# A change to a kernel

A Trainium2 kernel in raw Bass for eight cores. Each change is traced through the code before it is run; then its result is given, and at the end why.

## The inputs

From the reference program:

~~~python
D_MODEL = 1024
BATCH = 1
SEQ = 1024
DEPTH = 1
CHUNK = 64
PLE_DIM = 256
EPS = 1e-6
A_HEADS = 8
A_HEAD_DIM = 64
A_WIDTH = A_HEADS * A_HEAD_DIM
A_LOOKBACK = 8
A_BAND = A_LOOKBACK + 1
REL_CLIP = 128
N_REL = 2 * REL_CLIP + 1
B_HEADS = 4
B_KEY_DIM = 128
B_VAL_DIM = 128
B_QK_WIDTH = B_HEADS * B_KEY_DIM
B_V_WIDTH = B_HEADS * B_VAL_DIM
CONV_WIDTH = 4
B_CONV_CH = 2 * B_QK_WIDTH + B_V_WIDTH
D_FF = ((8 * D_MODEL // 3 + 255) // 256) * 256
N_BRANCH = 2
SPLIT_A = 3 * A_WIDTH
SPLIT_CONV = SPLIT_A + B_CONV_CH
SPLIT_Z = SPLIT_CONV + B_V_WIDTH
SPLIT_BETA = SPLIT_Z + B_HEADS
SPLIT_DECAY = SPLIT_BETA + B_HEADS
D_IN = SPLIT_DECAY + N_BRANCH * D_MODEL
kernel_name = "hybrid_chunked_attn_gated_deltanet_block"
_drawn_inputs = setup_inputs
def setup_inputs(seed: int = 0) -> dict:
    key = jax.random.key(seed)
    ks = jax.random.split(key, 24)
    f32 = jnp.float32
    def nrm(k, shape, scale):
        return jax.random.normal(k, shape, f32) * scale
    def gain(k, shape):
        return 1.0 + 0.1 * jax.random.normal(k, shape, f32)
    x = jax.random.normal(ks[0], (BATCH, SEQ, D_MODEL), f32)
    p = jax.random.normal(ks[1], (DEPTH, BATCH, SEQ, PLE_DIM), f32)
    g_mix = gain(ks[2], (DEPTH, D_MODEL))
    w_in = nrm(ks[3], (DEPTH, D_MODEL, D_IN), D_MODEL ** -0.5)
    conv_w = nrm(ks[4], (DEPTH, CONV_WIDTH, B_CONV_CH), CONV_WIDTH ** -0.5)
    a_log = jnp.log(jax.random.uniform(ks[5], (DEPTH, B_HEADS), f32, 1.0, 16.0))
    dt = jnp.exp(jax.random.uniform(ks[6], (DEPTH, B_HEADS), f32,
                                    np.log(1e-3), np.log(1e-1)))
    dt_bias = dt + jnp.log(-jnp.expm1(-dt))
    rel_bias = nrm(ks[7], (DEPTH, A_HEADS, N_REL), 0.1)
    w_onorm = gain(ks[8], (DEPTH, B_VAL_DIM))
    w_branch_a = nrm(ks[9], (DEPTH, A_WIDTH, D_MODEL), A_WIDTH ** -0.5)
    w_branch_b = nrm(ks[10], (DEPTH, B_V_WIDTH, D_MODEL), B_V_WIDTH ** -0.5)
    w_out = nrm(ks[11], (DEPTH, D_MODEL, D_MODEL), D_MODEL ** -0.5)
    g_ffn = gain(ks[12], (DEPTH, D_MODEL))
    w_gate_up = nrm(ks[13], (DEPTH, D_MODEL, 2 * D_FF), D_MODEL ** -0.5)
    w_down = nrm(ks[14], (DEPTH, D_FF, D_MODEL), D_FF ** -0.5)
    g_ple = gain(ks[15], (DEPTH, D_MODEL))
    w_ple_gate = nrm(ks[16], (DEPTH, D_MODEL, D_MODEL), D_MODEL ** -0.5)
    w_ple_proj = nrm(ks[17], (DEPTH, PLE_DIM, D_MODEL), PLE_DIM ** -0.5)
    g_final = gain(ks[18], (D_MODEL,))
    return {"x": x, "p": p, "g_mix": g_mix, "w_in": w_in, "conv_w": conv_w,
            "a_log": a_log, "dt_bias": dt_bias, "rel_bias": rel_bias, "w_onorm": w_onorm,
            "w_branch_a": w_branch_a, "w_branch_b": w_branch_b, "w_out": w_out,
            "g_ffn": g_ffn, "w_gate_up": w_gate_up, "w_down": w_down,
            "g_ple": g_ple, "w_ple_gate": w_ple_gate, "w_ple_proj": w_ple_proj,
            "g_final": g_final}
def setup_inputs(seed=0):
    import zlib
    import numpy as np
    out = dict(_drawn_inputs(seed))
    spreads = {}
    factors = {'rel_bias': 8.0, 'g_ple': 3.601}
    for name, (base, spread) in spreads.items():
        noise = np.random.default_rng([zlib.crc32(name.encode()), seed]).standard_normal(out[name].shape)
        drawn = base * np.exp(spread * noise) if base else spread * noise
        out[name] = __import__('jax').numpy.asarray(drawn.astype(out[name].dtype))
    for name, factor in factors.items():
        out[name] = (out[name] * factor).astype(out[name].dtype)
    return out
~~~

## The kernel

This version passes the check below. Parts that the changes do not touch are left out, as marked.

~~~python
import numpy as np
import concourse.bass as bass
from concourse import mybir
from contextlib import ExitStack
CORES, P, D = 8, 128, 1024
S = 1024
KT = D // P
HALF = KT // 2
TILES = S // P
OWN = S - P
A_HEADS, A_DIM, LOOKBACK, REL_CLIP, CHUNK = 8, 64, 8, 128, 64
PAIRS = A_HEADS // 2
WINDOW = 5 * P
OLD = S - WINDOW
HALFW = WINDOW // 2
VALUE_TILES = WINDOW // P
BANK = 512
# ... lines 18 to 37 left out
class Job:
    def __init__(self, kind, pieces, tokens=None, feature=None):
        self.kind, self.pieces, self.tokens, self.feature = kind, pieces, tokens, feature
        self.width = BANK if tokens is None else tokens[1] - tokens[0]
# ... lines 42 to 67 left out
Z_JOB = next(j for j, job in enumerate(JOBS) if job.kind == "z")
# ... lines 69 to 101 left out
VALUE_JOBS = [j for j, job in enumerate(JOBS) if job.kind == "value"]
# ... lines 103 to 109 left out
for _name, _i in _order:
    _b = job_of(_name).pieces[_i][0]
    _ends_block, _ends_job = _last_use[_b] == (_name, _i), _i == len(job_of(_name).pieces) - 1
    if _ends_block or _ends_job:
        _count += 1
        MARKED.add((_name, _i))
# ... lines 116 to 149 left out
    last = before(w_slot, n)[0]
# ... lines 151 to 160 left out
LAST_OLD = max(j for j, job in enumerate(JOBS) if job.tokens is not None and job.tokens[0] < OLD)
# ... lines 162 to 170 left out
ATTENTION_SLOTS = A_HEADS + 2
# ... lines 172 to 194 left out
CONV_JOBS = [j for j, job in enumerate(JOBS) if job.kind == "conv"]
LAST_THIRD = {JOBS[j].feature: n for n, j in enumerate(CONV_JOBS) if JOBS[j].tokens[1] == S}
CONV_FEATURES = [JOBS[j].feature for j, job in enumerate(JOBS)
# ... lines 198 to 205 left out
def end_of(j):
    return next((n for n, js in enumerate(ENDED) if j in js), -1)
# ... lines 208 to 214 left out
def stages():
    at = {}
# ... lines 217 to 228 left out
    for h, step in enumerate(HEAD_STEPS):
# ... lines 230 to 258 left out
    for r in range(ROUNDS):
        put(r0 - (1 if r else 2) + 2 * r, "spread", r)
        for n, name in enumerate(("n32", "u32", "n64", "u64")):
# ... lines 262 to 269 left out
    last = c0 + 3 * (TILES - 1)
# ... lines 271 to 273 left out
    for n, step in enumerate((c0 + 10, c0 + 16, last + 3, ATTENTION0 - 1)):
        put(step, "bias", n)
# ... lines 276 to 285 left out
def count_before(name, step, place):
    return sum(1 for n in range(step + 1) for at, (what, _) in enumerate(STAGES[n])
# ... lines 288 to 309 left out
def hybrid_block(nc, x_t, x_own, p_t, blocks, consts_d, params_d, gains_d, bias_d, out_d, gc_rows):
    f32, f32r = mybir.dt.float32, mybir.dt.float32r
    ALU, ACT, AX = mybir.AluOpType, mybir.ActivationFunctionType, mybir.AxisListType
    ctx = ExitStack()
    with ctx:
# ... lines 315 to 319 left out
        h_new = at("h_new", [P, 2, KT, WINDOW], f32r, 24 * K)
# ... lines 321 to 333 left out
        ka = at("ka", [P, PAIRS, WINDOW], f32, 8 * K)
        qa = at("qa", [P, PAIRS, P], f32, 18 * K)
# ... lines 336 to 354 left out
        bias = at("bias", [P, A_HEADS, WINDOW], f32, 128 * K)
        gate_sb = at("gate_sb", [P, 2 * D], f32, 148 * K)
        z_sb = at("z_sb", [P, BANK], f32, 156 * K)
        z_unit = at("z_unit", [P, BANK], f32, 158 * K)
        sc = [at(f"sc{n}", [P, WINDOW], f32, 96 * K + 2560 * n) for n in range(2)]
        pr = [at("pr0", [P, WINDOW], f32, 101 * K), at("pr1", [P, WINDOW], f32, 118 * K)]
        prT = [at("prT0", [P, WINDOW], f32, 118 * K + 2560), at("prT1", [P, WINDOW], f32, 114 * K)]
        y_tok = [at(f"y_tok{n}", [P, BANK], f32, (124 + 2 * n) * K) for n in range(2)]
# ... lines 363 to 365 left out
        prod = [at(f"prod{n}", [P, BANK], f32, (96 + 2 * n) * K) for n in range(2)]
# ... lines 367 to 370 left out
        gains = [at(f"gain{n}", [P, D], f32, o * K) for n, o in enumerate((144, 0, 4))]
        xg = at("xg", [P, D], f32, 140 * K)
        sig = [at(f"sig{n}", [P, BANK], f32, (144 + 2 * n) * K) for n in range(2)]
# ... lines 374 to 389 left out
        nmax, row_sum, r_sum = tiny("nmax", 2), tiny("row_sum", 4), tiny("r_sum", 2)
# ... lines 391 to 395 left out
        raw += [at(f"raw{RAW + s}", [P, 1024], f32, o * K) for s, o in enumerate((128, 132, 136, 8, 12, 124, 114, 118))]
# ... lines 397 to 399 left out
        def w_part(n, a):
            s = w_slot(n)
            if s < EARLY_W:
                return w_early[s][a][:, :]
            if s < EARLY_W + MID_W:
                s -= EARLY_W
                return h_new[:, a, 2 * s:2 * s + 2, 0:BANK]
            if s == OLD_W:
                return w_old[a][:, :]
            return w_late[s - EARLY_W - MID_W][a][:, :]
        def w_columns(n, a, part):
            w = w_part(n, a)
            return w[:, part, :] if EARLY_W <= w_slot(n) < EARLY_W + MID_W else w[:, part * BANK:(part + 1) * BANK]
        def raw_block(n):
            r = raw[raw_slot(n)][:, :]
            return r.rearrange("p (k n) -> p k n", k=2) if EARLY_W <= w_slot(n) < EARLY_W + MID_W else r
        ident = consts[:, C_IDENT:C_IDENT + P]
        ones = consts[:, C_ONES:C_ONES + P]
        cum = consts[:, C_CUM:C_CUM + P]
        decay_mask = consts[:, C_MASK:C_MASK + P]
        onorm = consts[:, C_ONORM:C_ONORM + P]
# ... lines 421 to 428 stand in the diff
        banks = [*acc, pair_a[:, 0:BANK], pair_a[:, BANK:2 * BANK], *one, pair_b[:, BANK:2 * BANK]]
        def by_head(bank):
            return bank.rearrange("p (h i) -> p h i", i=P)
        def blocks_of(bank, n):
            return bank.rearrange("p (m i) -> p m i", i=n)
        tok_ps, kk_ps = by_head(one2[:, :]), by_head(pair_b[:, :])
        turn_ps, state_ps = by_head(one[0]), by_head(one[1])
        kq_ps, q_ps = by_head(pair_b[:, 0:BANK]), by_head(pair_b[:, BANK:2 * BANK])
        n32_ps = [blocks_of(pair_a[:, n * BANK:n * BANK + BANK // 2], SUB) for n in range(2)]
        u32_ps = [blocks_of(pair_a[:, n * BANK + BANK // 2:(n + 1) * BANK], SUB) for n in range(2)]
        n64_ps = u64_ps = blocks_of(pair_b[:, 0:BANK], 64)
        def sem(name):
            return ctx.enter_context(nc.semaphore(name))
        def sems(names):
            return [sem(n) for n in names.split()]
        params_loaded, consts_loaded, own_loaded, p_loaded, out_stored = sems(
            "params_loaded consts_loaded own_loaded p_loaded out_stored")
        x_loaded = [sem(f"x_loaded{k}") for k in range(KT)]
        raw_loaded = [sem(f"raw_loaded{s}") for s in range(RAW + len(MORE_AT) + len(ONCE_AT))]
        mask_loaded = [sem(f"mask_loaded{s}") for s in range(2)]
        gain_loaded = [sem(f"gain_loaded{n}") for n in range(3)]
        gcb_loaded = [sem(f"gcb_loaded{s}") for s in range(2)]
        bias_loaded = [sem(f"bias_loaded{n}") for n in range(A_HEADS // 2)]
        gc_stored = sem("gc_stored")
        hi_made, lo_made, multiplied, emptied_dve, emptied_act = sems(
            "hi_made lo_made multiplied emptied_dve emptied_act")
        h_hi_made, h_lo_made, sq_act, sq_added, sum_ready, rstd_made, rows_made, cols_ready, cols_read = sems(
            "h_hi_made h_lo_made sq_act sq_added sum_ready rstd_made rows_made cols_ready cols_read")
        wg_zeroed, wg_hi, wg_made, g8_ready = sems("wg_zeroed wg_hi wg_made g8_ready")
        rate_made, decay_in, decay_ln, g_made, gc_ready, gc_read, gct_ready, gct_made, gc_done, gdiff_made = sems(
            "rate_made decay_in decay_ln g_made gc_ready gc_read gct_ready gct_made gc_done gdiff_made")
        tap_made, conv_made, silu_made = sems("tap_made conv_made silu_made")
        tok_ready, kk_ready, squares_made, ss_made, r_made, cb_made, dec_made, kdec_made, aT_made, diag_made, ck_made = sems(
            "tok_ready kk_ready squares_made ss_made r_made cb_made dec_made kdec_made aT_made diag_made ck_made")
        tt_made, inv_made, spread_made, spread_pool, t64_made, n32_ready, ns32_made, u32_ready, t32_made, n64_ready, ns64_made, u64_ready, tt_final = sems(
            "tt_made inv_made spread_made spread_pool t64_made n32_ready ns32_made u32_ready t32_made n64_ready ns64_made u64_ready tt_final")
        v_ready, vtok_made, ks_ready, R_made, tr_ready, w_made, ds_ready, kept_made, state_made = sems(
            "v_ready vtok_made ks_ready R_made tr_ready w_made ds_ready kept_made state_made")
        kq_ready, q_made, pT_made, qs_ready, oq_made, gamq_made, o_made, o_inv_made, o_normed, yb_made = sems(
            "kq_ready q_made pT_made qs_ready oq_made gamq_made o_made o_inv_made o_normed yb_made")
        sc_ready, sc_read, max_made, pr_made, prT_ready, prT_made, oa_ready, ya_made = sems(
            "sc_ready sc_read max_made pr_made prT_ready prT_made oa_ready ya_made")
        yT_ready, yT_hi, yT_lo, merged_made, mT_ready, mT_hi, mT_lo = sems(
            "yT_ready yT_hi yT_lo merged_made mT_ready mT_hi mT_lo")
        x_made, x_sq, xg_made, hT_ready, hT_hi, hT_lo, rstdx_made = sems(
            "x_made x_sq xg_made hT_ready hT_hi hT_lo rstdx_made")
        sil_made, hid_made, hidT_ready, hidT_hi, hidT_lo, p_hi, p_lo, sig_made, out_act, out_dve, merge_read, gate_made, z_made, quarter_ready = sems(
            "sil_made hid_made hidT_ready hidT_hi hidT_lo p_hi p_lo sig_made out_act out_dve merge_read gate_made z_made quarter_ready")
        def lo_wait(eng, n):
            eng.wait_ge(lo_made, n + 1)
        def make_hi(act, n):
            act.wait_ge(raw_loaded[raw_slot(n)], 16 * (RAW_BEFORE[n][1] + 1))
            if W_BEFORE[n] is not None:
                act.wait_ge(multiplied, mark_before(n))
            nc.scalar.activation(w_part(n, 0), raw_block(n), ACT.Copy).then_inc(hi_made, 1)
        def make_lo(dve, n):
            dve.wait_ge(hi_made, n + 1)
            nc.vector.tensor_tensor(w_part(n, 1), raw_block(n), w_part(n, 0).bitcast(f32), ALU.subtract).then_inc(lo_made, 1)
        class Ahead:
            def __init__(self, make):
                self.make, self.next = make, 0
            def to(self, last):
                while self.next <= min(last, N_BLOCKS - 1):
                    self.make(self.next)
                    self.next += 1
# ... lines 494 to 503 left out
        def tile_of(t):
            return slice(t * P, (t + 1) * P)
        def window(tokens):
            return slice(tokens[0] - OLD, tokens[1] - OLD)
        def half_of(c):
            return slice(c * BANK, (c + 1) * BANK)
# ... lines 510 to 515 left out
        def mats(r):
            return slice(ROUND * r, ROUND * (r + 1))
        def quarter(n):
            return slice(SUB * n, SUB * (n + 1))
# ... lines 520 to 523 left out
        LOWER, UPPER = slice(0, 64), slice(64, P)
        block = ctx.enter_context(nc.Block())
        @block.sync
        def _(sp):
# ... lines 528 to 533 left out
            for n in RAW_ORDER:
                last = RAW_BEFORE[n][0]
                if n in MORE_AT:
# ... lines 537 to 539 left out
                    else:
                        sp.wait_ge(sc_read, (4, 4, 5, A_HEADS, A_HEADS)[s])
# ... lines 542 to 562 left out
        def _(pool):
# ... lines 564 to 567 left out
            def add_gc(h):
                src = gc_rows.rearrange("(t h) i -> h t i", h=B_HEADS)[h].unsqueeze(0).to_broadcast([P, TILES, P])
                pool.wait_ge(mask_loaded[h % 2], 16 * (h // 2 + 1))
                pool.dma_start(gcb[h % 2][:, :, :], src, accum_op=ALU.add).then_inc(gcb_loaded[h % 2], 16)
# ... lines 572 to 608 left out
        def _(act):
# ... lines 610 to 639 left out
            A(rstd[:, :], pair_b[:, :], ACT.Ln, bias=eps_col, scale=1.0 / D)
# ... lines 641 to 663 left out
            for step in range(ATTENTION0):
# ... lines 665 to 667 left out
                for name, n in STAGES[step]:
# ... lines 669 to 678 left out
                    if name == "decay":
# ... lines 680 to 685 left out
                        A(lb[:, :], sp_a[:, :], ACT.Ln, bias=1.0)
                        A(sp_b[:, :], sp_b[:, :], ACT.Ln, bias=1.0).then_inc(decay_ln, 1)
                    if name == "cum":
                        log_exp()
                        act.wait_ge(gc_ready, 1)
                        A(gc_sb[:, :], one[1][:, 0:MATS], ACT.Copy).then_inc(gc_read, 1)
                        A(neg_gc[:, :], one[1][:, 0:MATS], ACT.Copy, scale=-1.0)
                        A(gam[:, :], one[1][:, 0:MATS], ACT.Exp).then_inc(gc_read, 1)
                        A(g_end[:, :], one[1][:, MATS:2 * MATS], ACT.Exp).then_inc(gc_read, 1)
# ... lines 695 to 705 left out
                    if name == "norm":
                        log_exp()
                        act.wait_ge(ss_made, n + 1)
                        A(of_head(ln_ss, n), of_head(ss, n), ACT.Ln, bias=eps_col)
# ... lines 710 to 712 left out
                    if name == "prep":
# ... lines 714 to 717 left out
                        A(dec7[:, n, :], gcb[n % 2][:, own, :], ACT.Exp, bias=col(neg_gc, own, n))
                        for t in range(TILES):
                            last = A(gcb[n % 2][:, t, :], gcb[n % 2][:, t, :], ACT.Exp, bias=col(c_b, t, n))
# ... lines 721 to 745 left out
                    if name == "n64":
                        act.wait_ge(n64_ready, n + 1)
                        A(Ns64[UPPER, :, :], n64_ps[UPPER, :, :], ACT.Copy).then_inc(ns64_made, 1)
                    if name == "u64":
                        act.wait_ge(u64_ready, n + 1)
                        A(aT_all[LOWER, mats(n), UPPER], u64_ps[LOWER, :, :], ACT.Copy).then_inc(tt_final, 1)
# ... lines 752 to 761 left out
                    if name == "kq":
# ... lines 763 to 766 left out
                        A(ln_q[:, :], ssq[:, :], ACT.Ln, bias=eps_col)
# ... lines 768 to 775 left out
                    if name == "bias":
                        act.wait_ge(tr_ready, (3, 5, TILES, TILES)[n])
                        if n == A_HEADS // 2 - 1:
                            act.wait_ge(ds_ready, TILES - 1)
                        two = slice(2 * n, 2 * n + 2)
                        act.dma_start(bias[:, two, :], bias_d[:, two, :]).then_inc(bias_loaded[n], 16)
                    if name == "osum":
                        act.wait_ge(o_made, 1)
                        log_exp()
                        square_sums(o_sb, oq, sso)
                        A(ln_o[:, :], sso[:, :], ACT.Ln, bias=eps_col, scale=1.0 / B_DIM)
# ... lines 787 to 796 left out
            for u in range(ATTENTION_SLOTS):
                if u < A_HEADS:
                    act.wait_ge(max_made, u + 1)
                    if u >= 2:
                        act.wait_ge(prT_ready, u - 1)
                    A(pr[u % 2][:, :], sc[u % 2][:, :], ACT.Exp, bias=nmax[:, u % 2:u % 2 + 1],
                      accum_out=row_sum[:, u % 4:u % 4 + 1]).then_inc(pr_made, 1)
                if u == A_HEADS - 1:
                    act.wait_ge(yT_ready, 1)
                    A(yT[1][0][:, :, :], by_head(pair_a[:, half_of(1)]), ACT.Copy).then_inc(yT_hi, 1)
                if 1 <= u <= A_HEADS:
                    act.wait_ge(prT_ready, u)
                    if u >= 3:
                        act.wait_ge(oa_ready, u - 2)
                    A(prT[1 - u % 2][:, :], pair_b[:, 0:WINDOW], ACT.Copy).then_inc(prT_made, 1)
                if u == 2:
                    A(z_unit[:, :], z_unit[:, :], ACT.Ln, bias=1.0)
# ... lines 814 to 822 left out
            act.wait_ge(sc_read, A_HEADS)
# ... lines 824 to 826 left out
            act.wait_ge(prT_ready, A_HEADS)
# ... lines 828 to 834 left out
            A(yT[0][0][:, :, :], by_head(pair_a[:, half_of(0)]), ACT.Copy).then_inc(yT_hi, 1)
# ... lines 836 to 845 left out
            def squares(n, c):
# ... lines 847 to 850 left out
                if c == 0:
                    A(ss_eps[:, n:n + 1], ssx[:, 2 * n:2 * n + 1], ACT.Identity, bias=eps_col, scale=1.0 / D)
                    act.drain()
            def own_rstd(n):
                A(ln_x[:, n:n + 1], ssx[:, 2 * n + 1:2 * n + 2], ACT.Ln, bias=ss_eps[:, n:n + 1], scale=1.0 / D)
# ... lines 856 to 858 left out
            round_half(hT[0], 0, pair_a[:, half_of(0)], hT_ready, 1, hT_hi)
            squares(0, 0)
            ahead.to(makeable(last_block(("out", 0))))
            round_half(hT[0], 1, pair_a[:, half_of(1)], hT_ready, 2, hT_hi)
# ... lines 863 to 868 left out
            for i in range(GROUPS + 1):
# ... lines 870 to 875 left out
                if i >= 1:
# ... lines 877 to 880 left out
                    A(hidT[v % 2][0][:, :, :], one[v % 2][:, 0:GROUP].rearrange("p (k n) -> p k n", k=2), ACT.Copy
# ... lines 882 to 885 left out
            round_half(hT[0], 0, one[0][:, :], hT_ready, 3, hT_hi)
            ahead.to(last_block(("ple", 1), HALF))
            round_half(hT[0], 1, one[1][:, :], hT_ready, 4, hT_hi)
# ... lines 889 to 895 left out
            def quarter_of(q):
                return slice(BANK + q * GROUP, BANK + (q + 1) * GROUP)
# ... lines 898 to 904 left out
            A(ss_eps[:, 2:3], ssx[:, 4:5], ACT.Identity, bias=eps_col, scale=1.0 / D)
            job_done(act, ("ple", 1))
            A(sig[1][:, GROUP:], one[0][:, 0:GROUP], ACT.Sigmoid, scale=rstd_x[:, 1:2]).then_inc(sig_made, 1)
# ... lines 908 to 910 left out
            A(ss_eps[:, 3:4], ssx[:, 5:6], ACT.Identity, bias=ss_eps[:, 2:3], scale=1.0 / D)
# ... lines 912 to 916 left out
            A(ln_x[:, 2:3], ssx[:, 6:7], ACT.Ln, bias=ss_eps[:, 3:4], scale=1.0 / D)
# ... lines 918 to 923 left out
        def _(dve):
            V = nc.vector
            TTs, STT, TS = V.tensor_tensor, V.scalar_tensor_tensor, V.tensor_scalar
# ... lines 927 to 933 left out
            def add_squares(n):
# ... lines 935 to 937 left out
                TTs(sq[a][:, :], sq[a][:, :], sq[b][:, :], ALU.add).then_inc(sq_added, 1)
            ahead.to(0)
            for k in range(KT):
                gain = params[:, P_GMIX + k:P_GMIX + k + 1]
                dve.wait_ge(h_hi_made, 2 * k + 1)
                STT(h_old[1][:, k, :], x_sb[:, k, 0:OLD], gain, h_old[0][:, k, :].bitcast(f32), ALU.mult, ALU.subtract
                    ).then_inc(h_lo_made, 1)
                dve.wait_ge(h_hi_made, 2 * k + 2)
                STT(h_new[:, 1, k, :], x_sb[:, k, OLD:S], gain, h_new[:, 0, k, :].bitcast(f32), ALU.mult, ALU.subtract
# ... lines 947 to 952 left out
            def taps(buf, f):
# ... lines 954 to 956 left out
                for s in range(1, CONV):
                    if s > 1:
                        dve.drain()
                    last = STT(dst, moved(buf, s), tap(f, CONV - 1 - s), dst, ALU.mult, ALU.add)
                return last
            def taps_of_query(dst, src, f):
                dve.drain()
                last = TS(dst, src[:, Q_COLS - P:], tap(f, CONV - 1), None, ALU.mult)
                for s in range(1, CONV):
                    dve.drain()
                    last = STT(dst, src[:, Q_COLS - P - s:Q_COLS - s], tap(f, CONV - 1 - s), dst, ALU.mult, ALU.add)
                return last
            def empty(j):
# ... lines 970 to 975 left out
                elif job.kind == "key":
                    TTs(ka[:, f, window(job.tokens)], src, norm, ALU.mult).then_inc(emptied_dve, 1)
                else:
# ... lines 979 to 983 left out
                    else:
                        dst = qa[:, f, :]
                    V.tensor_copy(dst, more)
                    dve.drain()
                    TTs(dst, src, dst, ALU.add).then_inc(emptied_dve, 1)
                    if job.kind == "query":
                        dve.drain()
                        TTs(dst, dst, norm, ALU.mult)
            def finish_query(j):
                f = JOBS[j].feature
                dve.drain()
                TTs(cq[:, :], cq[:, :], rstd[:, S - Q_COLS:S], ALU.mult)
                taps_of_query(qb[:, f - FEATS, :], cq[:, :], f).then_inc(conv_made, 1)
            dve.wait_ge(rstd_made, 1)
            for buf in convin:
                V.memset(buf[:, 0:PAD], 0.0)
            empty(0)
            dve.wait_ge(g8_ready, 1)
            TTs(bd_rows[:, :], one2[0:16, :], rstd[0:16, :], ALU.mult).then_inc(rows_made, 1)
# ... lines 1003 to 1013 stand in the diff
            raw_d = gates8[:, :].rearrange("p (t c) -> p t c", c=8)[:, :, 4:8]
            g4 = g_log[:, :].rearrange("p (t c) -> p t c", c=4)
            b4 = beta[:, :].rearrange("p (t c) -> p t c", c=4)
            for step in range(ATTENTION0):
                if step < RECURSION0:
                    ahead.to(weights_by(step - 1))
                for name, n in STAGES[step]:
                    if name == "decay":
                        dve.wait_ge(cols_ready, 1)
                        V.tensor_copy(gates8[:, :], one[0][:, 0:64])
                        V.tensor_copy(rstd_tok[:, :], one[0][:, 64:104])
                        TS(neg_own[:, :], one[0][:, 96:104], -1.0, None, ALU.mult).then_inc(cols_read, 1)
                        dve.drain()
                        bias4 = params[:, P_DTB:P_DTB + 4].unsqueeze(1).to_broadcast([P, TILES, 4])
                        TTs(raw_d, raw_d, bias4, ALU.add)
                        dve.drain()
                        TS(g4, raw_d, 0.0, None, ALU.max)
                        TS(b4, raw_d, -1.0, None, ALU.mult)
                        dve.drain()
# ... lines 1033 to 1035 left out
                    if name == "rates":
                        dve.wait_ge(decay_ln, 1)
                        TS(beta[:, :], sp_a[:, :], 1.0, None, ALU.add)
                        TTs(g_log[:, :], g_log[:, :], sp_b[:, :], ALU.add)
# ... lines 1040 to 1043 left out
                        STT(g4, g4, -1.0, per_head, ALU.mult, ALU.mult).then_inc(g_made, 1)
                    if name == "ends":
                        dve.wait_ge(gc_read, 3)
                        TTs(gdiff[:, :], one[1][:, MATS:2 * MATS], gc_sb[:, :], ALU.subtract).then_inc(gdiff_made, 1)
                        TS(ngam[:, :], gam[:, :], -1.0, None, ALU.mult)
                        dve.drain()
                        STT(lb[:, :], gc_sb[:, :], -1.0, lb[:, :], ALU.mult, ALU.subtract)
                    if name == "ss":
                        dve.wait_ge(squares_made, n + 1)
                        V.tensor_reduce(of_head(ss, n), squared[:, :, :], AX.X, ALU.add).then_inc(ss_made, 1)
# ... lines 1054 to 1087 left out
                    if name == "ks":
# ... lines 1089 to 1091 left out
                        for h in range(B_HEADS):
                            last = STT(R[:, h, :], state_ps[:, h, :], col(ngam, n, h), kvb[:, n, h, :],
                                       ALU.mult, ALU.add)
# ... lines 1095 to 1098 left out
                    if name == "ds":
# ... lines 1100 to 1103 left out
                        elif n < TILES - 1:
                            dve.wait_ge(kept_made, n)
                            TTs(state[:, :, :], kept[:, :, :], state_ps, ALU.add).then_inc(state_made, 1)
                    if name == "pq":
                        dve.wait_ge(q_made, 1)
                        TS(rq[:, :], rq[:, :], B_DIM ** -0.5, None, ALU.mult)
                        for h in range(B_HEADS):
                            last = STT(pT[:, h, :], kq_ps[:, h, :], col(rk, TILES - 1, h), dec7[:, h, :],
# ... lines 1112 to 1115 left out
                    if name == "osum":
                        dve.wait_ge(oq_made, 1)
                        for h in range(B_HEADS):
                            last = STT(o_sb[:, h, :], state_ps[:, h, :], rq[:, h:h + 1], oq[:, h, :], ALU.mult, ALU.add)
                        last.then_inc(o_made, 1)
                    if name == "onorm":
                        dve.wait_ge(o_inv_made, 1)
                        for h in range(B_HEADS):
                            last = STT(o_sb[:, h, :], o_sb[:, h, :], ro[:, h:h + 1], onorm, ALU.mult, ALU.mult)
                        last.then_inc(o_normed, 1)
                    if name == "score":
                        biased(0)
                for j in ENDED[step - 1] if step else ():
                    if JOBS[j].kind == "conv_q":
                        finish_query(j)
                ahead.to(weights_by(step - 1))
                for j in ENDED[step]:
                    if not EMPTIED_BY_ACT[j]:
                        empty(j)
            def gated_b(c):
                job_done(dve, ("branch_b", c))
                dve.wait_ge(gate_made, c + 1)
                TTs(prod[c][:, :], acc[c][:, :], gate_sb[:, half_of(2 + c)], ALU.mult).then_inc(merge_read, 1)
            for u in range(ATTENTION_SLOTS):
                if u + 1 < A_HEADS:
                    biased(u + 1)
                if u == ATTENTION_SLOTS - 1:
                    gated_b(0)
                if u >= 2:
                    v = u - 2
# ... lines 1146 to 1152 stand in the diff
                    TTs(z_sb[:, :], z_sb[:, :], z_unit[:, :], ALU.mult)
                    dve.drain()
                    TTs(y_tok[1][:, :], o_sb[:, :, :].rearrange("p h n -> p (h n)"), z_sb[:, :], ALU.mult
                        ).then_inc(yb_made, 1)
                if u == A_HEADS - 1:
                    dve.wait_ge(yT_hi, 1)
                    TTs(yT[1][1][:, :, :], by_head(pair_a[:, half_of(1)]), yT[1][0][:, :, :].bitcast(f32), ALU.subtract
                        ).then_inc(yT_lo, 1)
                if u < ATTENTION_SLOTS - 1:
                    ahead.to(weights_by(ATTENTION0 + u - 1))
            def lo_half(dst, c, src, rounded, count, made):
                dve.wait_ge(rounded, count)
                TTs(dst[1][:, 4 * c:4 * c + 4, :], by_head(src), dst[0][:, 4 * c:4 * c + 4, :].bitcast(f32),
                    ALU.subtract).then_inc(made, 1)
            ahead.to(FIRST_LATE - 2)
            dve.wait_ge(yT_hi, 2)
            TTs(yT[0][1][:, :, :], by_head(pair_a[:, half_of(0)]), yT[0][0][:, :, :].bitcast(f32), ALU.subtract
                ).then_inc(yT_lo, 1)
            gated_b(1)
            ahead.to(makeable(last_block(("branch_b", 0))))
            for c in range(2):
                job_done(dve, ("branch_a", c))
                dve.wait_ge(gate_made, 3 + c)
                TTs(gate_sb[:, half_of(c)], one[c][:, :], gate_sb[:, half_of(c)], ALU.mult)
                dve.drain()
                TTs(merged[:, half_of(c)], prod[c][:, :], gate_sb[:, half_of(c)], ALU.add).then_inc(merged_made, 1)
# ... lines 1179 to 1181 left out
            def residual(c, src, gain):
                TTs(x_res[:, half_of(c)], x_res[:, half_of(c)], src, ALU.add).then_inc(x_made, 1)
# ... lines 1184 to 1190 left out
            for c in range(2):
                job_done(dve, ("out", c))
                residual(c, acc[c][:, :], 0)
                if c == 0:
                    ahead.to(makeable(last_block(("out", 0), HALF)))
                    lo_half(hT, 0, pair_a[:, half_of(0)], hT_hi, 1, hT_lo)
            ahead.to(makeable(last_block(("out", 1), HALF)))
            lo_half(hT, 1, pair_a[:, half_of(1)], hT_hi, 2, hT_lo)
# ... lines 1199 to 1202 left out
            for i in range(GROUPS + 1):
                if i < GROUPS:
# ... lines 1205 to 1208 left out
                    STT(hid[i % 2][:, :], acc[i % 2][:, GROUP:2 * GROUP], rstd_x[:, 0:1], sil[i % 2][:, :],
                        ALU.mult, ALU.mult).then_inc(hid_made, 1)
                if i >= 1:
                    v = i - 1
                    dve.wait_ge(hidT_hi, v + 1)
                    TTs(hidT[v % 2][1][:, :, :], one[v % 2][:, 0:GROUP].rearrange("p (k n) -> p k n", k=2),
# ... lines 1215 to 1224 left out
            lo_half(hT, 0, one[0][:, :], hT_hi, 3, hT_lo)
            ahead.to(last_block(("ple", 1), HALF))
            lo_half(hT, 1, one[1][:, :], hT_hi, 4, hT_lo)
            ahead.to(N_BLOCKS)
            def add_gated(cols_of, gate, made):
                dve.wait_ge(sig_made, made)
                job_done(dve, ("proj", 0 if made == 1 else 1))
                TTs(gate, gate, pair_a[:, cols_of], ALU.mult)
                dve.drain()
                TTs(x_res[:, cols_of], x_res[:, cols_of], gate, ALU.add).then_inc(x_made, 1)
# ... lines 1235 to 1238 left out
            for q in range(2):
                cols_of = slice(BANK + q * GROUP, BANK + (q + 1) * GROUP)
# ... lines 1241 to 1245 left out
            TS(out_sb[:, half_of(1)], xg[:, half_of(1)], rstd_x[:, 2:3], None, ALU.mult).then_inc(out_dve, 1)
        @block.tensor
        def _(pe):
            mm, tr = nc.tensor.matmul, nc.tensor.transpose
# ... lines 1250 to 1254 left out
            def piece(j, i, passes=PASSES):
# ... lines 1256 to 1265 left out
                if job.tokens is None:
                    own = tile_of(job.feature if job.kind == "value" else VALUE_TILES - 1)
                    for a, b in PASSES:
                        last = mm(bank_of(j), h_new[:, a, k, own], w_columns(n, b, part),
                                  start=(first and a + b == 0), stop=(end and a == 1))
                elif job.kind in ("conv_q", "query"):
                    w = [w_part(n, a)[:, part * P:(part + 1) * P] for a in range(2)]
                    both = bank_of(j)[:, :2 * job.width].rearrange("p (a n) -> p a n", a=2)
                    if not first:
                        mm(both[:, 0, :], w[1], h_new[:, 0, k, window(job.tokens)], start=False, stop=False)
                    last = mm(both, w[0], h_new[:, :, k, window(job.tokens)], start=first, stop=end)
                    if first:
                        last = mm(both[:, 0, :], w[1], h_new[:, 0, k, window(job.tokens)], start=False, stop=False)
                else:
                    for a, b in passes:
                        h = h_old[b][:, k, :] if job.tokens[0] < OLD else h_new[:, b, k, window(job.tokens)]
                        last = mm(bank_of(j)[:, :job.width], w_part(n, a)[:, part * P:(part + 1) * P], h,
                                  start=(first and a + b == 0), stop=(end and a == 1))
                marked(last, j, i)
            def gates(k, a):
                first, end = k + a == 0, k == KT - 1 and a == 1
                mm(one2[:, 0:OLD], wg[:, k, :], h_old[a][:, k, :], start=first, stop=False)
                mm(one2[:, OLD:BANK], wg[:, k, :], h_new[:, a, k, 0:BANK - OLD], start=False, stop=end)
                return mm(one2[:, BANK:S], wg[:, k, :], h_new[:, a, k, BANK - OLD:], start=first, stop=end)
            for k in range(KT):
                for j in range(FIRST_JOBS):
# ... lines 1292 to 1294 left out
                    pe.wait_ge(h_hi_made, 2 * k + (1 if j == 0 else 2))
                    h = h_old[0][:, k, :] if j == 0 else h_new[:, 0, k, window(JOBS[j].tokens)]
                    mm(bank_of(j)[:, :JOBS[j].width], w, h, start=(k == 0), stop=False)
                if k == 0:
                    pe.wait_ge(wg_made, 1)
                gates(k, 0)
                pe.wait_ge(h_lo_made, 2 * k + 2)
                for j in range(FIRST_JOBS):
                    piece(j, k, FIRST_LO)
                last = gates(k, 1)
            last.then_inc(g8_ready, 1)
            for half in range(2):
                for n, k in ((3, 0), (4, 4), (5, 6)):
                    pe.wait_ge(sq_added, n)
                    last = mm(pair_b[:, half_of(half)], first_ones[:, :], sq[k][:, half_of(half)], start=(k == 0), stop=(k == 6))
            last.then_inc(sum_ready, 1)
            def heads(out, left, right, ready):
                for h in range(B_HEADS):
                    last = mm(out[:, h, :], left(h), right(h), start=True, stop=True)
                last.then_inc(ready, 1)
# ... lines 1315 to 1329 stand in the diff
                    if name == "cols":
                        pe.wait_ge(consts_loaded, 16)
                        pe.wait_ge(rows_made, 1)
                        for t in range(TILES):
                            mm(one[0][:, t * 8:(t + 1) * 8], bd_rows[:, tile_of(t)], fold, start=True, stop=True)
                        for t in range(5):
                            last = tr(one[0][:, 64 + 8 * t:72 + 8 * t], rstd[0:8, tile_of(TILES - 5 + t)], ident[0:8, 0:8])
                        last.then_inc(cols_ready, 1)
                    if name == "cum":
                        pe.wait_ge(g_made, 1)
                        mm(one[1][:, 0:MATS], cum, g_log[:, :], start=True, stop=True)
                        mm(one[1][:, MATS:2 * MATS], ones, g_log[:, :], start=True, stop=True).then_inc(gc_ready, 1)
                    if name == "gc":
                        pe.wait_ge(gc_read, 1)
                        tr(pair_b[0:MATS, 0:P], gc_sb[:, :], ident).then_inc(gct_ready, 1)
                    if name == "tok":
                        pe.wait_ge(silu_made, n + 1)
                        if n:
                            pe.wait_ge(kdec_made, n)
                        else:
                            pe.wait_ge(cols_read, 1)
# ... lines 1351 to 1355 left out
                    if name == "kk":
# ... lines 1357 to 1360 left out
                        for t in range(TILES):
                            k_t = kvb[:, t, B_HEADS + n, :]
                            last = mm(kk_ps[:, t, :], k_t, k_t, start=True, stop=True)
                        last.then_inc(kk_ready, 1)
                    if name == "n32":
# ... lines 1366 to 1370 left out
                        for m in range(ROUND):
                            for half in range(2):
                                a, b = quarter(2 * half), quarter(2 * half + 1)
                                last = mm(n32_ps[half][b, m, :], aT_all[a, ROUND * n + m, b], Tc[a, ROUND * n + m, :],
                                          start=True, stop=True)
                        last.then_inc(n32_ready, 1)
                    if name == "u32":
                        pe.wait_ge(spread_pool if n else spread_made, max(n, 1))
                        pe.wait_ge(ns32_made, n + 1)
                        for m in range(ROUND):
                            for half in range(2):
                                a, b = quarter(2 * half), quarter(2 * half + 1)
                                inv_t = aT_all[b, ROUND * n + m, b]
                                last = mm(u32_ps[half][a, m, :], Ns32[b, m, :], inv_t, start=True, stop=True)
                                if half == 0:
                                    mm(u32_ps[half][b, m, :], inv_t, Ns32[b, m, :], start=True, stop=True)
                        last.then_inc(u32_ready, 1)
                    if name == "n64":
# ... lines 1389 to 1394 left out
                        for m in range(ROUND):
                            last = mm(n64_ps[UPPER, m, :], aT_all[LOWER, ROUND * n + m, UPPER], T64[n % 2][:, m, :],
                                      start=True, stop=True)
                        last.then_inc(n64_ready, 1)
                    if name == "u64":
# ... lines 1400 to 1402 left out
                        for m in range(ROUND):
                            last = mm(u64_ps[LOWER, m, :], Ns64[UPPER, m, :], aT_all[UPPER, ROUND * n + m, UPPER],
# ... lines 1405 to 1434 left out
                    if name == "kq":
                        pe.wait_ge(silu_made, len(CONV_FEATURES))
                        pe.wait_ge(tt_final, ROUNDS)
                        for h in range(B_HEADS):
                            mm(kq_ps[:, h, :], key(TILES - 1)(h), qb[:, h, :], start=True, stop=True)
# ... lines 1440 to 1445 left out
                    if name == "score":
                        scores(0)
                for j, i in PIECES[step]:
                    piece(j, i)
            def stream(name, x, out, start=0, end=None, begins=True, ends=True):
                pieces = LATE[name].pieces
                for i in range(len(pieces))[start:end]:
                    n, part, k = pieces[i]
                    if i == start or pieces[i - 1][0] != n:
                        lo_wait(pe, n)
                    for a, b in PASSES:
                        last = mm(out, x[a][:, k, :], w_columns(n, b, part), start=(begins and i == 0 and a + b == 0),
                                  stop=(ends and i == len(pieces) - 1 and a == 1))
                    marked(last, name, i)
            def turn_half(out, src, ready):
                for n in range(4):
                    last = tr(out[:, tile_of(n)], src[:, tile_of(n)], ident)
                last.then_inc(ready, 1)
            for u in range(ATTENTION_SLOTS):
                if u == A_HEADS - 1:
                    pe.wait_ge(yb_made, 1)
                    pe.wait_ge(sc_read, A_HEADS)
# ... lines 1468 to 1475 stand in the diff
                    stream(("branch_b", 0), yT[1], acc[0][:, :])
                if 1 <= u <= A_HEADS:
                    pe.wait_ge(pr_made, u)
                    if u == 1:
                        pe.wait_ge(oq_made, 1)
                    else:
                        pe.wait_ge(prT_made, u - 1)
                    for n in range(5):
                        last = tr(pair_b[:, tile_of(n)], pr[1 - u % 2][:, tile_of(n)], ident)
                    last.then_inc(prT_ready, 1)
                if u >= 2:
                    v = u - 2
                    pe.wait_ge(prT_made, v + 1)
                    if v == 0:
                        pe.wait_ge(o_made, 1)
# ... lines 1491 to 1497 stand in the diff
            pe.wait_ge(ya_made, A_HEADS)
            turn_half(pair_a[:, half_of(0)], y_tok[0], yT_ready)
            stream(("branch_b", 1), yT[1], acc[1][:, :], 2)
            pe.wait_ge(yT_lo, 2)
            stream(("branch_a", 0), yT[0], one[0][:, :])
            stream(("branch_a", 1), yT[0], one[1][:, :], 0, 2)
            pe.wait_ge(merged_made, 1)
            turn_half(pair_b[:, half_of(0)], merged[:, half_of(0)], mT_ready)
            stream(("branch_a", 1), yT[0], one[1][:, :], 2)
            pe.wait_ge(merge_read, 2)
            pe.wait_ge(mT_lo, 1)
            for c in range(2):
                stream(("out", c), mT, acc[c][:, :], 0, HALF)
                if c == 0:
                    pe.wait_ge(merged_made, 2)
                    turn_half(pair_b[:, half_of(1)], merged[:, half_of(1)], mT_ready)
            pe.wait_ge(mT_lo, 2)
            stream(("out", 0), mT, acc[0][:, :], HALF)
            stream(("out", 1), mT, acc[1][:, :], HALF, KT - 2)
            pe.wait_ge(xg_made, 1)
            turn_half(pair_a[:, half_of(0)], xg[:, half_of(0)], hT_ready)
# ... lines 1519 to 1522 left out
            turn_half(pair_a[:, half_of(1)], xg[:, half_of(1)], hT_ready)
# ... lines 1524 to 1527 left out
            def turn_hidden(v):
# ... lines 1529 to 1531 left out
                for n in range(2):
                    last = tr(one[v % 2][:, tile_of(n)], hid[v % 2][:, tile_of(n)], ident)
# ... lines 1534 to 1545 left out
            stream(("proj", 0), pT_ple, pair_a[:, half_of(0)])
# ... lines 1547 to 1551 left out
            turn_half(one[0], xg[:, half_of(0)], hT_ready)
            stream(("proj", 1), pT_ple, pair_a[:, half_of(1)])
            pe.wait_ge(xg_made, 4)
            turn_half(one[1], xg[:, half_of(1)], hT_ready)
            pieces = LATE[("ple", 1)].pieces
            quarters = [acc[1][:, 0:GROUP], one[0][:, 0:GROUP]]
            def ple_quarter(q, start, end):
                for i in range(start, end):
# ... lines 1560 to 1563 left out
                    for a, b in PASSES:
                        last = mm(quarters[q], hT[a][:, k, :], w[b], start=(i == 0 and a + b == 0),
# ... lines 1566 to 1589 left out
def streamed(w):
    k, n = w.shape[0] // (2 * P), w.shape[1] // BANK
    return w.reshape(k, 2, P, n, BANK).transpose(3, 0, 2, 1, 4).reshape(n, k, P, 2 * BANK)
def kernel(**inputs):
# ... lines 1594 to 1598 left out
    aw, qkv = A_HEADS * A_DIM, B_HEADS * B_DIM
    qa, ka = (held(w_in[:, aw * n:aw * (n + 1)]) for n in range(2))
# ... lines 1601 to 1610 left out
    parts = [kb, vb, va[0], *({"conv_q": qb, "key": ka, "query": qa}[kind][n:n + 1] for kind, n in OWN_ORDER), z, gates]
# ... lines 1612 to 1615 left out
    blocks = np.concatenate([x.reshape(-1, P, 2 * BANK) for x in parts]).astype(f, copy=False)
# ... lines 1617 to 1629 left out
    qi, kj = np.arange(P)[:, None], np.arange(WINDOW)[None, :]
    idx = np.clip(WINDOW - P + qi - kj, -REL_CLIP, REL_CLIP) + REL_CLIP
# ... lines 1632 to 1636 left out
    for c in range(CORES):
        own = slice(c * P, (c + 1) * P)
        tokens = np.zeros((S, D), f)
        tokens[OWN - c * P:] = x[:(c + 1) * P]
        valid = band & (kj >= WINDOW - (c + 1) * P)
        maps.append({
# ... lines 1643 to 1645 left out
            "bias": np.where(valid[:, None, :], table, f(NEG)).astype(f, copy=False)})
# ... lines 1647 to 1653 left out
~~~

## The check

Each version is built for the chip and then run in the instruction-level simulator with its race detector on. The run must end, and the outputs must be finite and agree with the reference within bounds. A version can fail by a data race, a semaphore race, a deadlock, NaN or inf, wrong values, a read of memory that it has not written, or a refusal by the build. The simulator fills memory that was never written with NaN and refuses most reads of bytes that still belong to an earlier tile.

## Change 1, to the kernel above

~~~diff
--- before.py
+++ after.py
@@ -421,8 +421,8 @@
         fold = consts[0:16, C_FOLD:C_FOLD + 8]
         eps_col = params[:, P_EPS:P_EPS + 1]
         acc2 = ctx.enter_context(nc.psum_tensor("acc2", [P, 2 * BANK], f32))
-        pair_a = ctx.enter_context(nc.psum_tensor("pair_a", [P, 2 * BANK], f32))
-        one2 = ctx.enter_context(nc.psum_tensor("one2", [P, 2 * BANK], f32))
+        four_banks = ctx.enter_context(nc.psum_tensor("four_banks", [P, 4 * BANK], f32))
+        pair_a, one2 = four_banks[:, 0:2 * BANK], four_banks[:, 2 * BANK:]
         pair_b = ctx.enter_context(nc.psum_tensor("pair_b", [P, 2 * BANK], f32))
         acc = [acc2[:, n * BANK:(n + 1) * BANK] for n in range(2)]
         one = [one2[:, n * BANK:(n + 1) * BANK] for n in range(2)]
@@ -1003,11 +1003,11 @@
             for j in range(1, FIRST_JOBS):
                 empty(j)
             def biased(h):
-                dve.wait_ge(sc_ready, h + 1)
+                dve.wait_ge(sc_ready, h // 2 + 1)
                 dve.wait_ge(bias_loaded[h // 2], 16)
                 if h >= 2:
                     dve.wait_ge(pr_made, h - 1)
-                STT(sc[h % 2][:, :], pair_a[:, 0:WINDOW], A_DIM ** -0.5, bias[:, h, :], ALU.mult, ALU.add
+                STT(sc[h % 2][:, :], four_banks[:, (h % 2) * WINDOW:(h % 2 + 1) * WINDOW], A_DIM ** -0.5, bias[:, h, :], ALU.mult, ALU.add
                     ).then_inc(sc_read, 1)
                 dve.drain()
                 V.tensor_reduce(nmax[:, h % 2:h % 2 + 1], sc[h % 2][:, :], AX.X, ALU.max, negate=True).then_inc(max_made, 1)
@@ -1146,7 +1146,7 @@
                     dve.wait_ge(oa_ready, v + 1)
                     V.reciprocal(r_sum[:, u % 2:u % 2 + 1], row_sum[:, v % 4:v % 4 + 1])
                     dve.drain()
-                    TS(y_tok[0][:, v * A_DIM:(v + 1) * A_DIM], one[u % 2][:, 0:A_DIM], r_sum[:, u % 2:u % 2 + 1], None,
+                    TS(y_tok[0][:, v * A_DIM:(v + 1) * A_DIM], one[1][:, (u % 2) * A_DIM:(u % 2 + 1) * A_DIM], r_sum[:, u % 2:u % 2 + 1], None,
                        ALU.mult).then_inc(ya_made, 1)
                 if u == 4:
                     dve.wait_ge(z_made, 1)
@@ -1315,15 +1315,18 @@
             def key(t):
                 return lambda h: kvb[:, t, B_HEADS + h, :]
             last_query = max(j for j, job in enumerate(JOBS) if job.kind == "query")
-            def scores(h):
-                if h == 0:
+            def scores(p):
+                if p == 0:
                     emptied(pe, last_query)
                     pe.wait_ge(tt_final, ROUNDS)
+                    pe.wait_ge(o_made, 1)
                 else:
-                    pe.wait_ge(sc_read, h)
-                rows = slice(A_DIM * (h % 2), A_DIM * (h % 2 + 1))
-                for a, e in ((0, BANK), (BANK, WINDOW)):
-                    last = mm(pair_a[:, a:e], qa[rows, h // 2, :], ka[rows, h // 2, a:e], start=True, stop=True)
+                    pe.wait_ge(sc_read, 2 * p)
+                for n in range(WINDOW // P):
+                    for half, rows in enumerate((LOWER, UPPER)):
+                        begin = half * WINDOW + n * P
+                        last = mm(four_banks[:, begin:begin + P], qa[rows, p, :], ka[rows, p, tile_of(n)],
+                                  start=True, stop=True)
                 last.then_inc(sc_ready, 1)
             for step in range(ATTENTION0):
                 for place, (name, n) in enumerate(STAGES[step]):
@@ -1468,8 +1471,8 @@
                     turn_half(pair_a[:, half_of(1)], y_tok[1], yT_ready)
                 for j, i in PIECES[ATTENTION0 + u]:
                     piece(j, i)
-                if u + 1 < A_HEADS:
-                    scores(u + 1)
+                if u % 2 and u + 1 < A_HEADS:
+                    scores((u + 1) // 2)
                 if u == A_HEADS + 1:
                     pe.wait_ge(yT_lo, 1)
                     emptied(pe, len(JOBS) - 1)
@@ -1491,7 +1494,7 @@
                     if v >= 2:
                         pe.wait_ge(ya_made, v - 1)
                     for n in range(5):
-                        last = mm(one[v % 2][:, 0:A_DIM], prT[v % 2][:, tile_of(n)],
+                        last = mm(one[1][:, (v % 2) * A_DIM:(v % 2 + 1) * A_DIM], prT[v % 2][:, tile_of(n)],
                                   va_tok[:, n, v * A_DIM:(v + 1) * A_DIM], start=(n == 0), stop=(n == 4))
                     last.then_inc(oa_ready, 1)
             stream(("branch_b", 1), yT[1], acc[1][:, :], 0, 2)
~~~

### Trace

1. Hunks in order.
 - PSUM: `pair_a` and `one2` become views of `four_banks`. Counting `acc2` as banks 0-1, `pair_a` is 2-3, `one2` is 4-5 and `pair_b` is 6-7.
 - `biased(h)`: waits `sc_ready >= h // 2 + 1` and reads `four_banks` columns (h%2)*640 to +640.
 - DVE normalisation: reads `one[1]` columns (u%2)*64 to +64, where it read `one[u % 2]`.
 - `scores(p)`: one call per head pair, ten 128-column matmuls, a new `o_made` wait, and `sc_read >= 2p`.
 - Call site: odd u only, `scores((u + 1) // 2)`.
 - PE value matmul: writes `one[1]` columns (v%2)*64, where it wrote `one[v % 2]`.

2. PSUM space: 2 + 4 + 2 = 8 banks, 16 KiB per partition, as before. `one2[:, :]`, `one2[0:16, :]` and `pair_a[:, half_of(1)]` slice a view with the same columns as before. Nothing grows, and bank starts stay aligned.

3. Score addresses. Even head (half 0): begins 0, 128, 256, 384 in bank 2, and 512 in bank 3. Odd head (half 1): 640, 768, 896 in bank 3, and 1024, 1152 in bank 4. Each matmul is 128 fp32 wide and every begin is a multiple of 128, so none crosses a bank. The last column is 1279, inside 2048. Each is `start=True, stop=True`, so clearing a bank's bits breaks no open sum.

4. Could two row tiles collide in one bank? LOWER and UPPER use different row groups. The issue order by bank is 2,3 / 2,3 / 2,3 / 2,4 / 3,4, so neighbours never share a bank. L(n=4) in bank 3 comes after U(n=2) in bank 3, with L(n=3) and U(n=3) between. U(n=3) occupies the same rows as U(n=2), and the Trainium skill on TensorE says matmuls start and end in program order. L(n=4) therefore starts only after U(n=3) has started behind U(n=2). That spacing makes a collision unlikely, though only by timing.

5. Score counts. `scores(0)` raises `sc_ready` to 1; `biased(0)` and `biased(1)` need 1. At u=1, `scores(1)` waits `sc_read >= 2`, raised by heads 0 and 1, which DVE reads in "score" and in its u=0 trip. It raises `sc_ready` to 2, which `biased(2)` at DVE u=1 needs. At u=3, `scores(2)` waits 4; `biased(3)` is DVE u=2. At u=5, `scores(3)` waits 6; `biased(5)` is DVE u=4. At u=7, u+1 = 8 stops it. The final `sc_ready` is 4, and `biased(7)` needs 4.

6. Does a cycle form? `biased(3)` at DVE u=2 comes before its wait for `oa_ready` 1. For `sc_read` 4 it needs `pr_made` 2, and ACT needs `max_made` 2 for that. At ACT u=2, the exp of head 2 needs `prT_ready` 1, which PE gives at u=1 after `scores(1)`. `biased(4)` at DVE u=3 needs `sc_ready` 3, from PE at u=3. PE reaches u=3 after its v=0 value matmul at u=2, which needs `prT_made` 1, and nothing later from DVE. `biased(3)` also needs only pair 1. The attention loop advances.

7. `scores(0)` now waits `o_made`, raised by DVE in "osum". If DVE or PE had "score" before the stages that feed "osum", this would lock. The placement of "score" is in the omitted lines. The printed branches list osum, onorm, then score, and nothing printed shows the reverse order. No deadlock is established.

8. Is bank 4 free when `scores(0)` writes its first 256 columns? `turn_ps` is `one[0]`. The old v=0 value matmul wrote the same bank behind `pe.wait_ge(o_made, 1)`, and the new call has that wait. `state_ps` in `one[1]` is read by `osum` before `o_made`, and the v=0 value write still waits for it.

9. Score reads against later writes: `sc_read >= 2p` means all heads of earlier pairs are read before banks 2-4 are rewritten. Value output is no longer in bank 4, so score and value writes do not share a bank. `turn_half(pair_a[:, half_of(1)], ...)` at u=7 stands behind `sc_read` 8.

10. Value output. PE writes columns (v%2)*64 of `one[1]`, and DVE reads with u%2 = v%2, so the columns match. Different heads of opposite parity are disjoint in columns. A `start=True` for v clears bits only, and v-1's five-matmul sum is complete by queue order, so the stored numbers survive.

11. Are DVE's read for head v-1 and PE's write for head v ordered? Both are in bank 5 now. PE's guard is `if v >= 2: pe.wait_ge(ya_made, v - 1)`, and `ya_made >= v-1` covers heads 0 to v-2 only. For v=1 there is no `ya_made` wait at all. DVE reads head 0 at its u=2 trip: `biased(3)`, wait `oa_ready` 1, reciprocal, drain, then `TS(... one[1][:, 0:64] ...)`.

12. Other waits that might close it. PE at u=3 waits `sc_read` 4, from `biased(3)`, which DVE issues before that TS. It waits `pr_made` 3, which rests on `max_made` 3 from `biased(2)` at DVE u=1, also earlier. `prT_made` 2 comes from ACT at its u=2 trip and rests on PE's transposes and those same maxima. None follows the TS. Queue pieces between may wait on `lo_made`, and the weight schedule is left out, so one trip could be ordered by accident.

13. A later trip, v=6 at PE u=8: `ya_made >= 5` covers heads 0-4. DVE's read of head 5 is in its u=7 trip, after which comes `yT_lo`; PE waits for `yT_lo` only at u=9. `pr_made` 8 comes from `biased(7)` at DVE u=6. `prT_made` 7 comes from ACT's u=7 trip, whose `max_made` 8 is also from `biased(7)`. So the head 5 read and the head 6 write are unordered by every printed attention wait.

14. Does the disjoint column range save it? The Trainium skill on PSUM says two engines on one bank and quadrant at once collide even at disjoint columns, and asks for guards by bank. Both accesses cover all 128 partitions, hence all four quadrants. The former `one[0]`/`one[1]` alternation made the lag of two heads sound; with a single bank the same lag is one head short.

15. Weighing. Addresses, counts and values hold. The fault is the PE value write for head v against the DVE read for head v-1 in bank 5, first possible at v=1 and repeated through the loop. The unseen position of "score" leaves a smaller chance of deadlock. The forecast is a PSUM bank conflict reported as a data race.

Verdict before the run: it fails with a data race (chance of passing: 12 in 100).

### Result

The version failed with a data race.

~~~text
PsumBankConflict: PSUM bank conflict (core 0): PE WRITE(four_banks) and the earlier PE WRITE(four_banks) both use PSUM bank 3, partitions 0-31, and nothing orders them: the earlier instruction is PE instruction #1576 and engine PE is only synchronized with PE instructions through #1540. PSUM collision: two Tensor Engine matmuls from different row tiles (stationary operands at SBUF partitions 64 and 0, tiling mode 64x128) write the same PSUM bank quadrant (partitions 0-127 and 0-127) without ordering. The PE array runs different row tiles of one tiling mode concurrently; on trn2 this is NRT error 1004 (PSUM_COLLISION) at 4 or more fp32 columns per matmul and silently wrong sums at 1-2 columns.
Prior Instruction I-4456 :  PE Matmult out=[dt.float32@four_banks_set+896:[[2048, 128], [1, 128]]] in=[dt.float32@ka_71_set+164096:[[2560, 64], [1, 128]], dt.float32@qa_72_set+32768:[[512, 64], [1, 128]]] start_tensor_calc=True stop_tensor_calc=True tile_size=(64, 128) tile_position=(64, 0) 
Current Instruction I-4459 :  PE Matmult out=[dt.float32@four_banks_set+512:[[2048, 128], [1, 128]]] in=[dt.float32@ka_71_set+512:[[2560, 64], [1, 128]], dt.float32@qa_72_set:[[512, 64], [1, 128]]] start_tensor_calc=True stop_tensor_calc=True tile_size=(64, 128) tile_position=(0, 0) 
~~~

## Trying a fix

Step 4 found this pair: I-4456 is U(n=2) at offset 896, I-4459 L(n=4) at 512, both bank 3. Queue order does not separate these row tiles; a completion wait on U(n=2) does. The same patch closes step 11's bank 5 fault with `ya_made >= v`.

~~~diff
--- before.py
+++ after.py
@@ -1004,5 +1004,5 @@
                 empty(j)
             def biased(h):
-                dve.wait_ge(sc_ready, h // 2 + 1)
+                dve.wait_ge(sc_ready, 2 * (h // 2 + 1))
                 dve.wait_ge(bias_loaded[h // 2], 16)
                 if h >= 2:
@@ -1326,6 +1326,10 @@
                     for half, rows in enumerate((LOWER, UPPER)):
                         begin = half * WINDOW + n * P
+                        if half == 0 and n == 4:
+                            pe.wait_ge(sc_ready, 2 * p + 1)
                         last = mm(four_banks[:, begin:begin + P], qa[rows, p, :], ka[rows, p, tile_of(n)],
                                   start=True, stop=True)
+                        if half == 1 and n == 2:
+                            last.then_inc(sc_ready, 1)
                 last.then_inc(sc_ready, 1)
             for step in range(ATTENTION0):
@@ -1492,6 +1496,6 @@
                     if v == 0:
                         pe.wait_ge(o_made, 1)
-                    if v >= 2:
-                        pe.wait_ge(ya_made, v - 1)
+                    if v >= 1:
+                        pe.wait_ge(ya_made, v)
                     for n in range(5):
                         last = mm(one[1][:, (v % 2) * A_DIM:(v % 2 + 1) * A_DIM], prT[v % 2][:, tile_of(n)],
~~~

Each pair now raises `sc_ready` twice: U(n=2) releases L(n=4), and the last matmul releases DVE at 2, 4, 6 or 8. The next pair is held by `sc_read`. The value write of head v waits for DVE's read of head v-1, issued in DVE trip v+1, whose scores PE has already issued. The tighter `ya_made` wait could close a cycle through left-out weight or `z_made` waits; that is the main risk. Chance of passing: 85 in 100.

The patched version passed the check.

The run confirms that the patched version has no reported race or deadlock and gives correct values; it was not run on a chip. The patch cures the bank 3 fault: L(n=4) waits for U(n=2) itself to complete. PE gives up running on past `U(n=3)` without a wait, and head v's value matmuls lose their overlap with DVE's read of head v-1. The `ya_made` hunk was not tested alone. The pair-wise scores stay.

## Why change 1 failed

The rule comes from the Trainium skill on PSUM and from the message: different row tiles of one tiling mode may not write one bank and quadrant at the same time, and software must order them. Before the change, one call to `scores(h)` used a single row group, and `sc_read` separated the heads.

Bank 5 falls under a second rule: a TensorE write and a VectorE read of one bank and quadrant need an order even at disjoint columns. Two alternating banks had made the lag of two heads enough.

Chip effect: not run. The message gives error 1004 for concurrent row tiles at four or more columns; whether this pair, with two matmuls between them, would really overlap was not measured.

The trace in hindsight. The forecast reached the outcome by a cause other than the reported one: steps 11 to 15 chose the Tensor value write against the Vector read in bank 5, which the message does not name. Step 4 found the reported pair but dropped it with "That spacing makes a collision unlikely". Its bank list is right on recount, but nothing printed made the second write wait for the first to complete.

Step 15's "Addresses, counts and values hold" passes over what the addresses do: they put both row tiles in bank 3, which needs a wait. Its "The fault is the PE value write" is therefore false as an account of this failure. The bank 5 hazard follows from the printed waits and is likely real, though no run shows it; the patched version closes it with `pe.wait_ge(ya_made, v)`. Step 7 left the place of "score" open, on omitted lines. The patched version keeps the `o_made` wait and passes, which settles that doubt.

To carry over. When matmuls from different SBUF row groups are interleaved, list the PSUM bank of every output and for two row tiles of one tiling mode that share a bank and quadrant, require that some wait, direct or through another engine, or an explicit drain makes the first complete before the second starts, even if other matmuls stand between them.
